# A change to a kernel

A Trainium2 kernel in Tile. Each change is traced through the code before it is run; then its result is given, and at the end why.

## The inputs

From the reference program:

~~~python
D_MODEL = 1024
BATCH = 1
SEQ = 2048
DEPTH = 1
PLE_DIM = 256
MLA_HEADS = 4
QK_NOPE_DIM = 128
QK_ROPE_DIM = 64
QK_HEAD_DIM = QK_NOPE_DIM + QK_ROPE_DIM
V_HEAD_DIM = 128
Q_LORA_RANK = 256
KV_LORA_RANK = 128
ROPE_THETA = 10000.0
MLA_WIDTH = MLA_HEADS * V_HEAD_DIM
Q_BLOCK = 128
MLSTM_HEADS = 4
MLSTM_HEAD_DIM = 128
MLSTM_WIDTH = MLSTM_HEADS * MLSTM_HEAD_DIM
CONV_WIDTH = 4
CHUNK = 64
D_MIX = MLA_WIDTH + MLSTM_WIDTH
IN_SIZES = (Q_LORA_RANK, KV_LORA_RANK, QK_ROPE_DIM, MLSTM_WIDTH, MLSTM_WIDTH, MLSTM_WIDTH, MLSTM_WIDTH, MLSTM_HEADS, MLSTM_HEADS)
D_IN = sum(IN_SIZES)
D_FF = ((8 * D_MODEL + 3 * 256 - 1) // (3 * 256)) * 256
EPS = 1e-6
kernel_name = "hymba_mla_mlstm_layer"
_drawn_inputs = setup_inputs
def setup_inputs(seed: int = 0) -> dict:
    key = jax.random.key(seed)
    ks = jax.random.split(key, 26)
    f32 = jnp.float32
    def nrm(k, shape, scale):
        return jax.random.normal(k, shape, f32) * scale
    def gain(k, shape):
        return 1.0 + 0.05 * jax.random.normal(k, shape, f32)
    L = DEPTH
    x = nrm(ks[0], (BATCH, SEQ, D_MODEL), 1.0)
    p = nrm(ks[1], (DEPTH, BATCH, SEQ, PLE_DIM), 1.0)
    offset = jax.random.randint(ks[2], (BATCH, 1), 0, 1024, dtype=jnp.int32)
    positions = (offset + jnp.arange(SEQ, dtype=jnp.int32)[None, :]).astype(jnp.int32)
    return {
        "x": x,
        "p": p,
        "positions": positions,
        "attn_pre_norm": gain(ks[3], (L, D_MODEL)),
        "attn_post_norm": gain(ks[4], (L, D_MODEL)),
        "w_in": nrm(ks[5], (L, D_MODEL, D_IN), D_MODEL ** -0.5),
        "q_norm": gain(ks[6], (L, Q_LORA_RANK)),
        "kv_norm": gain(ks[7], (L, KV_LORA_RANK)),
        "w_uq": nrm(ks[8], (L, Q_LORA_RANK, MLA_HEADS * QK_HEAD_DIM), Q_LORA_RANK ** -0.5),
        "w_ukv": nrm(ks[9], (L, KV_LORA_RANK, MLA_HEADS * (QK_NOPE_DIM + V_HEAD_DIM)), KV_LORA_RANK ** -0.5),
        "conv_w": nrm(ks[10], (L, CONV_WIDTH, 2 * MLSTM_WIDTH), CONV_WIDTH ** -0.5),
        "conv_b": nrm(ks[11], (L, 2 * MLSTM_WIDTH), 0.02),
        "gate_bias_i": nrm(ks[12], (L, MLSTM_HEADS), 0.1),
        "gate_bias_f": 3.0 + nrm(ks[13], (L, MLSTM_HEADS), 0.5),
        "mlstm_norm": gain(ks[14], (L, MLSTM_WIDTH)),
        "w_out": nrm(ks[15], (L, D_MIX, D_MODEL), D_MIX ** -0.5),
        "ffn_pre_norm": gain(ks[16], (L, D_MODEL)),
        "ffn_post_norm": gain(ks[17], (L, D_MODEL)),
        "w_gate": nrm(ks[18], (L, D_MODEL, D_FF), D_MODEL ** -0.5),
        "w_up": nrm(ks[19], (L, D_MODEL, D_FF), D_MODEL ** -0.5),
        "w_down": nrm(ks[20], (L, D_FF, D_MODEL), D_FF ** -0.5),
        "w_ple_proj": nrm(ks[21], (L, PLE_DIM, D_MODEL), PLE_DIM ** -0.5),
        "w_ple_gate": nrm(ks[22], (L, D_MODEL, D_MODEL), D_MODEL ** -0.5),
    }
def setup_inputs(seed=0):
    import zlib
    import numpy as np
    out = dict(_drawn_inputs(seed))
    spreads = {}
    factors = {'q_norm': 7.204,
     'kv_norm': 4.168,
     'conv_b': 28.607,
     'gate_bias_i': 200.0,
     'gate_bias_f': 30.832,
     'mlstm_norm': 8.0}
    for name, (base, spread) in spreads.items():
        noise = np.random.default_rng([zlib.crc32(name.encode()), seed]).standard_normal(out[name].shape)
        drawn = base * np.exp(spread * noise) if base else spread * noise
        out[name] = __import__('jax').numpy.asarray(drawn.astype(out[name].dtype))
    for name, factor in factors.items():
        out[name] = (out[name] * factor).astype(out[name].dtype)
    return out
~~~

## The kernel

This version passes the check below. Parts that the changes do not touch are left out, as marked.

~~~python
import math
from contextlib import ExitStack
import concourse.bass as bass
import concourse.tile as tile
from concourse import mybir
F32 = mybir.dt.float32
F32R = mybir.dt.float32r
I32 = mybir.dt.int32
AF = mybir.ActivationFunctionType
ALU = mybir.AluOpType
AX = mybir.AxisListType
PSUM = bass.MemoryType.PSUM
DRAM = bass.MemoryType.DRAM
P = 128
D = 1024
T = 2048
TB = 512
NB = T // TB
KD = D // P
DFF = 2816
KF = DFF // P
PLE = 256
H = 4
EPS = 1e-6
QK_SCALE = 192.0 ** -0.5
DH_SCALE = 128.0 ** -0.5
NEG = -1e30
MAGIC_RSQRT = float(0x5F3759DF)
MAGIC_ROUND = 12582912.0
def two_pi_parts():
    import numpy as np
    from fractions import Fraction
    pi = Fraction("3.14159265358979323846264338327950288419716939937510582097494459")
    rest, parts = 2 * pi, []
    for _ in range(6):
        e = math.floor(math.log2(float(rest)))
        step = Fraction(2) ** (e - 10)
        part = (rest // step) * step
        parts.append(float(part))
        rest -= part
    return parts
class Layer:
    def __init__(self, ctx, tc, a):
        self.ctx, self.tc, self.nc, self.a = ctx, tc, tc.nc, a
        self.later, self.soon, self.side = [], [], []
    def pool(self, stack, name, bufs=1, space=None):
        kw = {} if space is None else {"space": space}
        return stack.enter_context(self.tc.tile_pool(name=name, bufs=bufs, reuse_waits="tile", **kw))
    def setup(self):
# ... lines 50 to 52 left out
        def const(name, shape):
            t = c.tile(shape, F32, name=name)
            nc.scalar.dma_start(out=t, in_=a[name])
            return t
# ... lines 57 to 59 left out
        self.convp = const("convp", [P, 40])
        self.ones = c.tile([P, P], F32, name="ones")
        nc.vector.memset(self.ones, 1.0)
        R = H * T // P
        self.cols = c.tile([P, 3, R], F32, name="g_cols")
        self.dec = c.tile([P, R], F32, name="g_dec")
        self.rmean = {}
        for n in (1024, 256, 128):
            self.rmean[n] = c.tile([P, 1], F32, name=f"rmean{n}")
# ... lines 69 to 72 left out
        self.qk = [dt([8, P, 2 * TB], F32, name=f"qk{i}") for i in range(2)]
# ... lines 74 to 86 left out
        self.h2 = [dt([KD, P, TB], F32, name=f"h2_{b}") for b in range(NB)]
    def tt(self, eng, out, x, y, op):
        (self.nc.gpsimd if eng == "pool" else self.nc.vector).tensor_tensor(out=out, in0=x, in1=y, op=op)
    def split(self, src, hi, lo, hi_eng="act", lo_eng="dve"):
        if hi_eng == "act":
            self.nc.scalar.copy(out=hi, in_=src)
        else:
            self.nc.vector.tensor_copy(out=hi, in_=src)
        self.tt(lo_eng, lo, src, hi.bitcast(F32), ALU.subtract)
    def mm3(self, out, w, x, start, stop):
        mm = self.nc.tensor.matmul
        mm(out, w[0], x[0], start=start, stop=False)
        mm(out, w[0], x[1], start=False, stop=False)
        mm(out, w[1], x[0], start=False, stop=stop)
    def rsqrt(self, pool, name, m, shape):
        v = self.nc.vector
        y = pool.tile(shape, F32, name=name + "_y", bufs=2)
        b = pool.tile(shape, F32, name=name + "_b", bufs=2)
        v.tensor_scalar(y.bitcast(I32), m.bitcast(I32), -0.5, MAGIC_RSQRT, ALU.mult, ALU.add)
        for _ in range(3):
            v.tensor_tensor(b, y, y, ALU.mult)
            v.scalar_tensor_tensor(b, b, -0.5, m, ALU.mult, ALU.mult)
            v.scalar_tensor_tensor(y, b, 1.5, y, ALU.add, ALU.mult)
        return y
    def rms_begin(self, pool, acc, n, name="nrm"):
        nc = self.nc
        st = self.aux()
        for j in range(4):
            nc.tensor.matmul(st[:, j:j + 1], acc[:, j * P:(j + 1) * P], self.rmean[n], start=True, stop=True)
        m = pool.tile([P, 4], F32, name=name + "_m", bufs=2)
        nc.vector.tensor_scalar(m, st[:, 0:4], EPS, None, ALU.add)
        return self.rsqrt(pool, name, m, [P, 4])
    def rms_diag(self, pool, y):
        dg = pool.tile([P, TB], F32, name="ct", bufs=self.ct_bufs).rearrange("p (a b) -> p a b", a=4)
        self.nc.vector.tensor_tensor(dg, self.ident.unsqueeze(1).broadcast_to([P, 4, P]),
                                     y.unsqueeze(2).broadcast_to([P, 4, P]), ALU.mult)
        return dg
    def rms_end(self, pool, y, dg=None):
        nc = self.nc
        if dg is None:
            dg = self.rms_diag(pool, y)
        rb = self.aux()
        nc.tensor.matmul(rb, self.ones, dg.rearrange("p a b -> p (a b)"), start=True, stop=True)
        r = pool.tile([P, TB], F32, name="nrm_r", bufs=2)
        nc.scalar.copy(out=r, in_=rb)
        return r
    def rms_later(self, acc, n, then):
        def begin():
            y = self.rms_begin(self.g, acc, n)
            def diag():
                dg = self.rms_diag(self.g, y)
                self.soon.append(lambda: then(self.rms_end(self.g, y, dg)))
            self.later.append(diag)
        self.later.append(begin)
    def run_later(self):
        todo, self.later = self.later, []
        for f in todo:
            f()
    def run_soon(self):
        todo, self.soon = self.soon, []
        for f in todo:
            f()
    def behind(self):
        return self.tc.issue_after(self.nc.cur_bb.bb.instructions[-1])
    def tick(self):
        if self.side:
            self.side.pop(0)()
    def bank(self):
        return self.ps.tile([P, TB], F32, name="ps")
    def aux(self):
        return self.psx.tile([P, TB], F32, name="psx")
    def square_sum(self, acc, src, first, eng="pool", tag="sq"):
        nc, g = self.nc, self.g
        if first:
            nc.scalar.activation(out=acc, in_=src, func=AF.Square)
            return
        sq = g.tile([P, TB], F32, name=tag, bufs=self.sq_bufs if tag == "sq" else 2)
        nc.scalar.activation(out=sq, in_=src, func=AF.Square)
        self.tt(eng, acc, acc, sq, ALU.add)
    def acc_tile(self):
        return self.g.tile([P, TB], F32, name="acc", bufs=self.acc_bufs)
    def load(self, src, alt=False):
        name, n = ("ct", self.ct_bufs) if alt else ("ld", self.ld_bufs)
        t = self.g.tile([P, TB], F32, name=name, bufs=n)
        self.nc.sync.dma_start(out=t, in_=src)
        return t
    def x_pair(self, src, lo_eng="dve"):
        g = self.g
        hi = g.tile([P, TB], F32R, name="xh", bufs=28)
        lo = g.tile([P, TB], F32R, name="xl", bufs=28)
        self.split(src, hi, lo, "act", lo_eng)
        return hi, lo
    def w_pair(self, src, n=TB, lo_eng="dve"):
        g = self.g
        hi = g.tile([P, TB], F32R, name="wh", bufs=self.w_bufs)
        lo = g.tile([P, TB], F32R, name="wl", bufs=self.w_bufs)
        self.split(src[:, :n], hi[:, :n], lo[:, :n], "act", lo_eng)
        return hi, lo
    def w_load(self, src, n=TB):
        t = self.g.tile([P, TB], F32, name="wr", bufs=self.wr_bufs)
        self.nc.sync.dma_start(out=t[:, :n], in_=src)
        return t
    def x_ops(self, get):
        g, tt = self.g, self.tt
        ops = [[] for _ in range(7)]
        for kk in range(4):
            b11, b12 = get(kk, 0), get(kk, 1)
            b21, b22 = get(4 + kk, 0), get(4 + kk, 1)
            t1 = g.tile([P, TB], F32, name="tt", bufs=2)
            t2 = g.tile([P, TB], F32, name="tt", bufs=2)
            ops[0].append(self.x_pair(b11, "pool"))
            tt("dve", t1, b12, b11, ALU.subtract)
            tt("dve", t2, b22, t1, ALU.subtract)
            ops[1].append(self.x_pair(t2, "pool"))
            ops[2].append(self.x_pair(b21, "pool"))
            tt("dve", b12, b22, b12, ALU.subtract)
            ops[3].append(self.x_pair(b12, "dve"))
            ops[4].append(self.x_pair(t1, "pool"))
            tt("dve", b21, t2, b21, ALU.subtract)
            ops[5].append(self.x_pair(b21, "dve"))
            ops[6].append(self.x_pair(b22, "pool"))
        return ops
    def w_ops(self, w1, w2):
        g, tt = self.g, self.tt
        a11, a12 = self.w_load(w1[:, 0:512]), self.w_load(w1[:, 512:1024])
        a21, a22 = self.w_load(w2[:, 0:512]), self.w_load(w2[:, 512:1024])
        def tmp():
            return g.tile([P, TB], F32, name="st", bufs=2)
        s1, s2 = tmp(), tmp()
        tt("pool", s1, a21, a22, ALU.add)
        o0 = self.w_pair(a11, lo_eng="pool")
        tt("dve", s2, s1, a11, ALU.subtract)
        o1 = self.w_pair(s2)
        o2 = self.w_pair(a12, lo_eng="pool")
        tt("pool", a21, a11, a21, ALU.subtract)
        o3 = self.w_pair(a21)
        o4 = self.w_pair(s1)
        o5 = self.w_pair(a22, lo_eng="pool")
        tt("dve", a12, a12, s2, ALU.subtract)
        o6 = self.w_pair(a12)
        return [o0, o1, o2, o3, o4, o5, o6]
    def strassen(self, xo, pairs, emit):
        nc, g, tt = self.nc, self.g, self.tt
        def ct():
            return g.tile([P, TB], F32, name="ct", bufs=self.ct_bufs)
        def prod(ps, w, x, kk, start, stop):
            s = slice(kk * P, (kk + 1) * P)
            self.mm3(ps, (w[0][:, s], w[1][:, s]), x[kk], start, stop)
        n = len(pairs)
        for j, (w1, w2) in enumerate(pairs):
            wo = self.w_ops(w1, w2)
            ps = [self.bank() for _ in range(7)]
            if j in (0, n - 1):
                for kk in range(4):
                    for i in range(7):
                        prod(ps[i], wo[i], xo[i], kk, kk == 0, kk == 3)
                        if i in (1, 3, 5):
                            with self.behind():
                                self.tick()
                    with self.behind():
                        if kk == 2:
                            self.run_soon()
                        if kk == 1:
                            self.run_later()
            else:
                for i in range(7):
                    for kk in range(4):
                        prod(ps[i], wo[i], xo[i], kk, kk == 0, kk == 3)
                    with self.behind():
                        self.tick()
                        if i in (1, 5):
                            self.run_soon()
                        if i == 3:
                            self.run_later()
            with self.behind():
                self.run_soon()
                self.run_later()
            p1, p6, p2, p7, p5, p4, p3 = ps
            c1, u2, c2, u3, c5, c22 = (ct() for _ in range(6))
            nc.scalar.copy(out=c1, in_=p1)
            tt("dve", u2, p6, c1, ALU.add)
            nc.scalar.copy(out=c2, in_=p2)
            tt("pool", c1, c2, c1, ALU.add)
            emit(j, 0, 0, c1)
            tt("dve", u3, p7, u2, ALU.add)
            nc.scalar.copy(out=c5, in_=p5)
            tt("dve", c22, p5, u3, ALU.add)
            emit(j, 1, 1, c22)
            tt("dve", u3, u3, p4, ALU.subtract)
            emit(j, 1, 0, u3)
            tt("pool", u2, c5, u2, ALU.add)
            tt("dve", u2, p3, u2, ALU.add)
            emit(j, 0, 1, u2)
    def phase1(self):
        nc, a, V = self.nc, self.a, self.vecs
        st = ExitStack()
        with st:
            g = self.g = self.pool(st, "inp")
            self.ps = self.pool(st, "ps", bufs=7, space=PSUM)
            self.psx = self.pool(st, "psx", bufs=1, space=PSUM)
            self.ld_bufs, self.w_bufs, self.ct_bufs = 5, 7, 8
            self.wr_bufs, self.acc_bufs, self.sq_bufs = 4, 2, 1
            self.acc_l, self.y_l = {}, {}
            x0, rs = self.lead()
            def ops(get):
                def unit(k, t):
                    x = get(k, t)
                    nc.vector.scalar_tensor_tensor(x, x, V[:, k:k + 1], rs[t], ALU.mult, ALU.mult)
                    return x
                return self.x_ops(unit)
            def next_x(k, t, alt=False):
                return self.load(a["xT"][k, :, (2 + t) * TB:(3 + t) * TB], alt)
            ys = {}
            def next_stats():
                for t in range(2):
                    acc = self.acc_tile()
                    for k in range(KD):
                        self.square_sum(acc, next_x(k, t), k == 0, "pool" if k % 2 else "dve")
                        yield
                    self.later.append(lambda t=t, acc=acc: ys.__setitem__(t, self.rms_begin(g, acc, 1024, "ys")))
            self.side = list(self.rope_steps())
            halo = self.project(0, ops(lambda k, t: x0[k, t]), None, next_stats())
            while 1 not in ys:
                self.run_soon()
                self.run_later()
            lat = self.query_latents(0)
            rs = [self.rms_end(g, ys[t]) for t in range(2)]
            self.queries(0, lat)
            xo = ops(lambda k, t: next_x(k, t, k % 2))
            self.project(1, xo, halo, None)
            self.queries(1, self.query_latents(1))
    def lead(self):
        nc, a, g, V = self.nc, self.a, self.g, self.vecs
        w, n = {}, 4
        def weight(i, o):
            raw = self.w_load(a["w_in"][i][:, o * 512:(o + 1) * 512])
            if (i, o) == (3, 1):
                hi, lo = (g.tile([P, TB], F32R, name="ct", bufs=self.ct_bufs) for _ in range(2))
                self.split(raw, hi, lo, "act", "pool")
                return hi, lo
            return self.w_pair(raw, lo_eng="pool" if i % 2 else "dve")
        def tl(name, dt=F32):
            return g.tile([P, TB], dt, name=name, bufs=self.ld_bufs if name == "ld" else 28)
# ... lines 330 to 334 left out
        ps, acc, y = {}, {}, {}
        def arrive(t, k):
            x = x0[k, t]
            nc.sync.dma_start(out=x, in_=a["xT"][k, :, t * TB:(t + 1) * TB])
            if k == 0:
                acc[t] = g.tile([P, TB], F32, name="ct", bufs=self.ct_bufs)
            self.square_sum(acc[t], x, k == 0, "dve" if t else "pool", "cv")
        def begin(t):
            y[t] = self.rms_begin(g, acc[t], 1024)
            y[t] = y[t], self.rms_diag(g, y[t])
        def end(t):
            rs[t] = self.rms_end(g, *y[t])
        def finish(t):
            for i in (2, 3, 0, 1):
                c = g.tile([P, TB], F32, name="ct", bufs=self.ct_bufs)
                nc.vector.tensor_tensor(c, ps[t][i], rs[t], ALU.mult)
                self.latent(0, i, t, c)
        todo = {(1, 1): lambda: (end(0), finish(0)), (1, 3): lambda: begin(1), (1, 5): lambda: end(1)}
        for t in range(2):
# ... lines 354 to 358 left out
            for k in range(KD):
# ... lines 360 to 365 left out
                for i in range(n):
                    if t == 0 and k % 4 == 0:
                        w[i, k // 4] = weight(i, k // 4)
                    s = slice(k % 4 * P, (k % 4 + 1) * P)
                    wi = w[i, k // 4]
                    self.mm3(ps[t][i], (wi[0][:, s], wi[1][:, s]), (hi, lo), k == 0, k == KD - 1)
                todo.get((t, k), lambda: None)()
        self.run_later()
        finish(1)
        return x0, rs
    def latent(self, tb, i, t, c):
        nc = self.nc
        b = 2 * tb + t
        if i == 3:
            nc.sync.dma_start(out=self.kg[:, b * TB:(b + 1) * TB], in_=c[:72])
            return
        nc.sync.dma_start(out=self.lat_raw[b][i], in_=c)
        kind = "kv" if i == 2 else "q"
        first = (b, kind) not in self.acc_l
        if first:
            self.acc_l[b, kind] = self.acc_tile()
        acc = self.acc_l[b, kind]
        self.square_sum(acc, c, first)
        if i == 2 or not first:
            def begin():
                self.y_l[b, kind] = self.rms_begin(self.g, acc, 128 if i == 2 else 256, "y" + kind)
            self.later.append(begin)
    def put(self, ps, dst, shape=None):
        c = self.g.tile([P, TB], F32, name="ct", bufs=self.ct_bufs)
        self.nc.scalar.copy(out=c, in_=ps)
        self.nc.sync.dma_start(out=dst, in_=c if shape is None else c.rearrange("p (j d) -> p j d", j=shape))
    def keys_values(self, tb):
        nc, a, g, V = self.nc, self.a, self.g, self.vecs
        st = {}
        def normalise(t):
            b = 2 * tb + t
            if t == 0:
                for z in range(2):
                    st[z] = g.tile([P, 2 * TB + 3], F32R, name="raw", bufs=2)
            x = self.load(self.lat_raw[b][2])
            r = self.rms_end(g, self.y_l[b, "kv"], st["d", t])
            nc.vector.scalar_tensor_tensor(x, x, V[:, 10:11], r, ALU.mult, ALU.mult)
            s = slice(t * TB, (t + 1) * TB)
            self.split(x, st[0][:, s], st[1][:, s])
        def diag(t):
            st["d", t] = self.rms_diag(g, self.y_l[2 * tb + t, "kv"])
        def weight(c0):
            raw = g.tile([P, TB], F32, name="ld", bufs=self.ld_bufs)
            nc.sync.dma_start(out=raw[:, :256], in_=a["w_ukv"][:, c0:c0 + 256])
            t = g.tile([P, TB], F32R, name="cv", bufs=2)
            hi, lo = t[:, :256], t[:, 256:]
            self.split(raw[:, :256], hi, lo)
            st["w", c0] = hi, lo
        def k_step(hh, i, t):
            w = st["w", hh * 256]
            s, x = slice(i * P, (i + 1) * P), slice(t * TB, (t + 1) * TB)
            ps = self.aux()
            self.mm3(ps, (w[0][:, s], w[1][:, s]), (st[0][:, x], st[1][:, x]), True, True)
            self.put(ps, self.k_n[2 * tb + t][2 * hh + i])
        def v_step(hh, t, jj):
            w = st["w", 512 + hh * 256]
            ps = self.aux()
            for j in range(2):
                s = slice(t * TB + (2 * jj + j) * P, t * TB + (2 * jj + j + 1) * P)
                self.mm3(ps[:, j * 256:(j + 1) * 256], (st[0][:, s], st[1][:, s]), w, True, True)
            dst = self.v_n[2 * tb + t][2 * jj:2 * jj + 2, :, hh * 256:(hh + 1) * 256]
            self.put(ps, dst.rearrange("j p d -> p j d"), 2)
        steps = [lambda: (diag(0), diag(1), weight(0)), lambda: normalise(0), lambda: (normalise(1), weight(512))]
        for hh in range(2):
            for c0 in (hh * 256, 512 + hh * 256):
                for x in range(2):
                    for y in range(2):
                        f = k_step if c0 < 512 else v_step
                        after = {256: 768}.get(c0) if (x, y) == (0, 0) else {0: 256}.get(c0) if (x, y) == (1, 1) else None
                        steps.append(lambda f=f, hh=hh, x=x, y=y, w=after: (f(hh, x, y), w and weight(w)))
        return steps
    def query_latents(self, tb):
        nc, g, V = self.nc, self.g, self.vecs
        lat = []
        for t in range(2):
# ... lines 446 to 448 left out
            for i in range(2):
# ... lines 450 to 453 left out
                else:
                    tags = ("tt", "st") if t else ("cv", "acc")
                    hi, lo = (g.tile([P, TB], F32R, name=tag, bufs=2) for tag in tags)
                    self.split(x, hi, lo, "act", "pool")
                    lat[t].append((hi, lo))
        return lat
    def queries(self, tb, lat):
        nc, a, g = self.nc, self.a, self.g
        for i0 in (2, 0, 1):
            w = self.w_pair(self.w_load(a["w_uq"][:, i0 * 512:(i0 + 1) * 512]), lo_eng="pool")
            for t in range(2):
# ... lines 465 to 476 left out
                if i0 == 2:
                    cs, sn = self.angles(b)
                    for z, (x, y, op) in enumerate(((0, 1, ALU.subtract), (1, 0, ALU.add))):
                        t1 = g.tile([P, TB], F32, name="ct", bufs=self.ct_bufs)
                        t2 = g.tile([P, TB], F32, name="ct", bufs=self.ct_bufs)
                        nc.vector.tensor_tensor(t1, rot[x], cs, ALU.mult)
                        nc.vector.tensor_tensor(t2, rot[y], sn, ALU.mult)
                        nc.gpsimd.tensor_tensor(t1, t1, t2, op)
                        nc.sync.dma_start(out=self.q_r[b][z], in_=t1)
                    self.rope_key(b, cs, sn)
    def angles(self, b):
        out = []
        for z in range(2):
            t = self.g.tile([P, TB], F32, name="ld", bufs=self.ld_bufs)
            for j in range(4):
                self.nc.sync.dma_start(out=t[32 * j:32 * j + 32, :], in_=self.cs[z, 32 * b:32 * b + 32, :])
            out.append(t)
        return out
    def rope_key(self, b, cs, sn):
        nc = self.nc
        tok = slice(b * TB, (b + 1) * TB)
        kc, ks = (self.g.tile([P, TB], F32, name="ld", bufs=self.ld_bufs) for _ in range(2))
        nc.sync.dma_start(out=kc[0:64], in_=self.kg[0:64, tok])
        nc.sync.dma_start(out=ks[0:32], in_=self.kg[32:64, tok])
        nc.sync.dma_start(out=ks[32:64], in_=self.kg[0:32, tok])
        nc.vector.tensor_tensor(kc[0:64], kc[0:64], cs[0:64], ALU.mult)
        nc.gpsimd.tensor_tensor(ks[0:64], ks[0:64], sn[0:64], ALU.mult)
        nc.vector.tensor_tensor(kc[0:32], kc[0:32], ks[0:32], ALU.subtract)
        nc.vector.tensor_tensor(kc[32:64], kc[32:64], ks[32:64], ALU.add)
        nc.sync.dma_start(out=self.k_r[b], in_=kc[0:64])
    def project(self, tb, xo, halo, stats):
        nc, a, g, V = self.nc, self.a, self.g, self.vecs
        T2 = 2 * TB
        new_halo = g.tile([P, 8, 3], F32, name="halo", bufs=2)
        raws = {}
        order = [(12, 13)] + [(4 + 2 * i, 5 + 2 * i) for i in range(4)] + [(14, 15), (16, 17), (18, 19)]
        if tb == 1:
            order = [(2, 3), (0, 1)] + order
        def emit(j, n, t, c):
            i = order[j][n]
            at = i, t
            b = 2 * tb + t
            if tb == 1 and at == (4, 0):
                self.gates()
            if stats is not None and (n, t) != (0, 1):
                next(stats, None)
            if i < 4:
                self.latent(tb, i, t, c)
            elif i < 12:
                i -= 4
                if i not in raws:
                    raws[i] = [g.tile([P, T2 + 3], F32, name="raw", bufs=2), 0]
                    raw = raws[i][0]
                    if tb == 0:
                        nc.gpsimd.memset(raw[:, 0:3], 0.0)
                    else:
                        nc.gpsimd.tensor_copy(out=raw[:, 0:3], in_=halo[:, i, :])
                raw = raws[i][0]
                nc.scalar.copy(out=raw[:, 3 + t * TB:3 + (t + 1) * TB], in_=c)
                raws[i][1] += 1
                if raws[i][1] == 2:
                    nc.gpsimd.tensor_copy(out=new_halo[:, i, :], in_=raw[:, T2:T2 + 3])
                    cw = self.convp[:, 5 * i:5 * i + 5]
                    for o in (0, TB):
                        cv = g.tile([P, TB], F32, name="cv", bufs=2)
                        nc.scalar.activation(out=cv, in_=raw[:, o:o + TB], func=AF.Identity,
                                             scale=cw[:, 0:1], bias=cw[:, 4:5])
                        for k in range(1, 4):
                            nc.vector.scalar_tensor_tensor(cv, raw[:, o + k:o + k + TB], cw[:, k:k + 1], cv,
                                                           ALU.mult, ALU.add)
                        nc.scalar.activation(out=cv, in_=cv, func=AF.Silu)
                        nc.sync.dma_start(out=self.qk[tb][i, :, o:o + TB], in_=cv)
                if at == (10, 1):
                    self.side += 9 * [lambda: None] + self.keys_values(tb)
            elif i < 16:
                nc.sync.dma_start(out=self.vT[tb][i - 12, :, t * TB:(t + 1) * TB], in_=c)
            else:
                h = i - 16
                nc.scalar.activation(out=c, in_=c, func=AF.Sigmoid)
                nc.gpsimd.tensor_tensor(c, c, V[:, 11 + h:12 + h].broadcast_to([P, TB]), ALU.mult)
                nc.sync.dma_start(out=self.so[tb][h, :, t * TB:(t + 1) * TB], in_=c)
        w = a["w_in"]
        self.strassen(xo, [(w[p], w[q]) for p, q in order], emit)
        while self.side:
            self.tick()
        return new_halo
    def rope_steps(self):
        nc, a, g = self.nc, self.a, self.g
        v, stt, ts, tt = nc.vector, nc.vector.scalar_tensor_tensor, nc.vector.tensor_scalar, nc.vector.tensor_tensor
        c2 = two_pi_parts()
        f = math.factorial
        m = {}
        self.cs = self.dram.tile([2, P, TB], F32, name="cs")
        def load():
            ropec = m["ropec"] = g.tile([P, 1], F32, name="ropec")
            nc.scalar.dma_start(out=ropec, in_=a["ropec"])
            t = [g.tile([P, 2 * TB + 3], F32, name="raw", bufs=2) for _ in range(2)]
            r, k, kl, kh = (t[i // 2][:, i % 2 * TB:(i % 2 + 1) * TB] for i in range(4))
            pos = g.tile([P, TB], I32, name="acc", bufs=self.acc_bufs)
            for b in range(NB):
                nc.scalar.dma_start(out=pos[32 * b:32 * b + 32, :],
                                    in_=a["positions"][b * TB:(b + 1) * TB].partition_broadcast(32))
            v.tensor_copy(out=r, in_=pos)
            ts(r, r, ropec[:, 0:1], None, ALU.mult)
            m["t"] = r, k, kl, kh
        def turns():
            r, k, kl, kh = m["t"]
            ts(k, r, 1.0 / (2.0 * math.pi), MAGIC_ROUND, ALU.mult, ALU.add)
            ts(k, k, MAGIC_ROUND, None, ALU.subtract)
            v.tensor_copy(out=kh.bitcast(F32R), in_=k)
            tt(kl, k, kh, ALU.subtract)
        def reduce(parts):
            r, k, kl, kh = m["t"]
            for c in parts:
                stt(r, kh, -c, r, ALU.mult, ALU.add)
                stt(r, kl, -c, r, ALU.mult, ALU.add)
        def square():
            h, co, s, z = m["t"]
            ts(h, h, 0.5, None, ALU.mult)
            tt(z, h, h, ALU.mult)
            ts(s, z, 1.0 / f(13), None, ALU.mult)
            ts(co, z, 1.0 / f(12), None, ALU.mult)
        def series(w, coefs):
            h, co, s, z = m["t"]
            x = co if w else s
            for d, sg in coefs:
                stt(x, x, sg / f(d), z, ALU.add, ALU.mult)
        def last():
            h, co, s, z = m["t"]
            stt(s, s, 1.0, h, ALU.add, ALU.mult)
            ts(co, co, 1.0, None, ALU.add)
            stt(h, s, 2.0, co, ALU.mult, ALU.mult)
            stt(z, s, -2.0, s, ALU.mult, ALU.mult)
            ts(z, z, 1.0, None, ALU.add)
            nc.scalar.dma_start(out=self.cs[0], in_=z)
            nc.scalar.dma_start(out=self.cs[1], in_=h)
# ... lines 613 to 615 left out
    def phase2(self):
        nc, a = self.nc, self.a
        st = ExitStack()
        with st:
# ... lines 620 to 624 left out
            self.Cst = mp.tile([P, H, 130], F32, name="Cst", bufs=2)
            nc.vector.memset(self.Cst, 0.0)
            self.mask2 = mp.tile([P, P], F32, name="mask2")
            nc.sync.dma_start(out=self.mask2, in_=a["mask_sl"])
            self.vaug = []
            for i in range(3):
                t = mp.tile([P, H, 130], F32, name=f"vaug{i}")
# ... lines 632 to 634 left out
    def gates(self):
        nc, a, gp = self.nc, self.a, self.g
        v, act = nc.vector, nc.scalar.activation
        NC = T // P
        R = H * NC
        def g(name, shape=(R, P)):
            return gp.tile(list(shape), F32, name="g_" + name, bufs=1)
        rows = []
        for _ in range(2):
            x = gp.tile([P, 4, P], F32, name="ct", bufs=self.ct_bufs)
# ... lines 645 to 647 left out
        self.rd = self.dram.tile([2, R, P], F32, name="g_rd")
# ... lines 649 to 663 left out
        ag = self.dram.tile([2, R], F32, name="g_ag")
# ... lines 665 to 676 left out
        md = self.dram.tile([3, R], F32, name="g_md")
# ... lines 678 to 697 left out
    def mlstm(self, gi):
        nc, mp = self.nc, self.mp
        v, mm = nc.vector, nc.tensor.matmul
        NC = T // P
        half, o2 = divmod(gi * 256, 2 * TB)
        b, off = divmod(gi * 256, TB)
        def bank():
            return self.psM.tile([P, TB], F32, name="ps_m")
        qk = mp.tile([P, 8, 256], F32, name="qk", bufs=2)
        nc.sync.dma_start(out=qk, in_=self.qk[half].rearrange("i p t -> p i t")[:, :, o2:o2 + 256])
        so = mp.tile([P, H, 256], F32, name="so", bufs=1)
        nc.sync.dma_start(out=so, in_=self.so[half].rearrange("h p t -> p h t")[:, :, o2:o2 + 256])
        vt = mp.tile([P, H, 256], F32, name="vt", bufs=1)
        nc.sync.dma_start(out=vt, in_=self.vT[half].rearrange("h p t -> p h t")[:, :, o2:o2 + 256])
        hb = mp.tile([P, 2, H, P], F32, name="hb", bufs=1)
        ss = mp.tile([P, 8], F32, name="ss", bufs=2)
        for cc in range(2):
# ... lines 715 to 722 left out
            mxb = mp.tile([P, H, P], F32, name="mxb", bufs=2)
            inb = mp.tile([P, H, P], F32, name="inb", bufs=2)
# ... lines 725 to 738 left out
            kw = mp.tile([P, H, P], F32, name="kw", bufs=1)
            v.tensor_tensor(kw, k_ps.rearrange("p (h l) -> p h l", l=P), cols[1].broadcast_to([P, H, P]), ALU.mult)
            Cn = mp.tile([P, H, 130], F32, name="Cst", bufs=2)
            dn = mp.tile([P, H], F32, name="dn", bufs=2)
# ... lines 743 to 763 left out
            for h in range(H):
                sq = mp.tile([P, P], F32, name="hsq", bufs=2)
                nc.scalar.activation(out=sq, in_=hb[:, cc, h], func=AF.Square, accum_out=ss[:, 4 * cc + h:4 * cc + h + 1])
            self.Cst = Cn
        m = mp.tile([P, 8], F32, name="hm", bufs=2)
# ... lines 769 to 772 left out
        o = mp.tile([P, H, 256], F32, name="mo", bufs=1)
# ... lines 774 to 780 left out
    def attention(self, st):
        nc, a = self.nc, self.a
        ap = self.ap = self.pool(st, "attn")
        self.identr = ap.tile([P, P], F32R, name="identr")
        nc.vector.tensor_copy(out=self.identr, in_=self.ident)
        mraw = ap.tile([P, 384], F32, name="mraw")
        nc.sync.dma_start(out=mraw, in_=a["mask_qk"])
        self.mask = ap.tile([P, 384], F32R, name="mask")
        nc.vector.tensor_copy(out=self.mask, in_=mraw)
        self.pz = []
        for s in range(2):
            t = ap.tile([P, 2, 256], F32R, name=f"pz{s}")
# ... lines 793 to 795 left out
        for h in range(H):
            self.kn, self.vn = [], []
            for qb in range(NB):
                self.kn.append(self.fetch(self.k_n[qb][h], "kn", 6))
                self.vn.append(self.fetch(self.v_n[qb][:, :, h * P:(h + 1) * P].rearrange("t p d -> p t d"), "vn", 6))
                if h == 0:
                    raw = ap.tile([P, TB], F32, name="araw", bufs=3)
                    for z in range(2):
                        nc.sync.dma_start(out=raw[64 * z:64 * z + 64], in_=self.k_r[qb])
                    hi, lo = (ap.tile([P, TB], F32R, name=f"kr{s}_{qb}") for s in range(2))
# ... lines 806 to 810 left out
    def fetch(self, src, name, bufs):
        ap = self.ap
        raw = ap.tile([P, TB], F32, name="araw", bufs=3)
        if len(src.shape) == 3:
            self.nc.sync.dma_start(out=raw.rearrange("p (t d) -> p t d", d=P), in_=src)
        else:
            self.nc.sync.dma_start(out=raw, in_=src)
        hi = ap.tile([P, TB], F32R, name=name + "h", bufs=bufs)
        lo = ap.tile([P, TB], F32R, name=name + "l", bufs=bufs)
        self.split(raw, hi, lo, "act", "pool")
        return hi, lo
    def attend(self, h, qb):
# ... lines 823 to 826 left out
        raw = ap.tile([P, TB], F32, name="araw", bufs=3)
        for z in range(4):
            nc.sync.dma_start(out=raw[32 * z:32 * z + 32], in_=self.q_r[qb][z % 2, 32 * h:32 * h + 32])
        qr = ap.tile([P, TB], F32R, name="qr", bufs=2)
        nc.scalar.copy(out=qr, in_=raw)
        nc.gpsimd.tensor_tensor(qr[64:128], raw[64:128], qr[64:128].bitcast(F32), ALU.subtract)
        nch = qb + 1
        mx = ap.tile([P, 4, nch], F32, name=f"mx{nch}", bufs=2)
        sm = ap.tile([P, 4, nch], F32, name=f"sm{nch}", bufs=2)
        pt = {}
        for j in range(4):
            qs = slice(j * P, (j + 1) * P)
            for c in range(nch):
# ... lines 840 to 842 left out
                s_ps = self.psS.tile([P, TB], F32, name="ps_s")
# ... lines 844 to 855 left out
                p = pt[j, c] = ap.tile([P, TB], F32, name="p", bufs=22)
                nc.scalar.activation(out=p[:, :w], in_=s_ps[:, :w], func=AF.Exp,
                                     bias=mx[:, j, c:c + 1], accum_out=sm[:, j, c:c + 1])
        fac = ap.tile([P, 4, nch], F32, name=f"fac{nch}", bufs=2)
        if nch == 1:
            v.reciprocal(fac, sm)
        else:
            rs = ap.tile([P, 4], F32, name="rs", bufs=2)
            mn = ap.tile([P, 4], F32, name="mn", bufs=2)
# ... lines 865 to 879 left out
        o_ps = self.psO.tile([P, TB], F32, name="ps_o")
        nkt = 4 * qb + 4
        for kt in range(nkt):
            j0 = max(0, kt - 4 * qb)
            t_ps = self.psT.tile([P, TB], F32, name="ps_t")
# ... lines 885 to 891 left out
            else:
                th = ap.tile([P, TB], F32R, name="pth", bufs=3)
                tl = ap.tile([P, TB], F32R, name="ptl", bufs=3)
# ... lines 895 to 900 left out
        o = ap.tile([P, TB], F32, name="ao", bufs=2)
        nc.scalar.copy(out=o, in_=o_ps)
        nc.sync.dma_start(out=self.mix[qb][h], in_=o)
    def phase3(self):
        nc, a, V = self.nc, self.a, self.vecs
        st = ExitStack()
        with st:
# ... lines 908 to 913 left out
            self.h2_done = 0
            def linear(xo, w, nt, tb, dst, accs, copy_eng="act"):
                for t in range(2):
                    accs[2 * tb + t] = self.acc_tile()
                seen = set()
                def emit(j, n, t, c):
                    b = 2 * tb + t
                    nc.sync.dma_start(out=dst[b][2 * j + n], in_=c)
                    self.square_sum(accs[b], c, b not in seen)
                    seen.add(b)
                self.strassen(xo, [(w[2 * j], w[2 * j + 1]) for j in range(nt // 2)], emit)
# ... lines 925 to 938 left out
            def make_f(b, r):
                for n in range(KD):
                    x = self.load(self.h1[b][n])
                    nc.vector.scalar_tensor_tensor(x, x, V[:, 24 + n:25 + n], r, ALU.mult, ALU.mult)
                    nc.sync.dma_start(out=self.f[b][n], in_=x)
                f_done.append(b)
# ... lines 945 to 950 left out
                def get(k, t):
                    b = 2 * tb + t
                    x = self.load(self.h1[b][k], k % 2)
                    nc.vector.scalar_tensor_tensor(x, x, V[:, 24 + k:25 + k], r[t], ALU.mult, ALU.mult)
                    return x
# ... lines 956 to 966 left out
            for b in range(NB):
                xs = [self.x_pair(self.load(self.hf[b][k]), "pool" if k % 3 == 0 else "dve") for k in range(KF)]
                acc = self.acc_tile()
                for n in range(KD):
# ... lines 971 to 982 left out
                    y = g.tile([P, TB], F32, name="ct", bufs=self.ct_bufs)
# ... lines 984 to 992 left out
    def second_norm(self, b, r):
        nc, V = self.nc, self.vecs
        for n in range(KD):
            y, h = self.load(self.y2[b][n]), self.load(self.h1[b][n])
            nc.vector.scalar_tensor_tensor(y, y, V[:, 32 + n:33 + n], r, ALU.mult, ALU.mult)
            nc.gpsimd.tensor_tensor(y, y, h, ALU.add)
            nc.sync.dma_start(out=self.h2[b][n], in_=y)
        self.h2_done = b + 1
    def gate_up(self, tb, xo):
        nc, a, g = self.nc, self.a, self.g
        sil, up = {}, {}
        def emit(j, n, t, c):
            if n == 0:
                nc.scalar.activation(out=c, in_=c, func=AF.Silu)
                sil[t] = c
            else:
                up[t] = c
            if t in sil and t in up:
                s = sil.pop(t)
                self.tt("pool" if t else "dve", s, up.pop(t), s, ALU.mult)
                nc.sync.dma_start(out=self.hf[2 * tb + t][j], in_=s)
        self.strassen(xo, [(a["w_gate"][j], a["w_up"][j]) for j in range(KF)], emit)
    def embed(self, tb, xo):
        nc, a, g = self.nc, self.a, self.g
        pp = []
        for t in range(2):
            for k in range(2):
                x = self.load(a["pT"][k, :, (2 * tb + t) * TB:(2 * tb + t + 1) * TB])
                hi = g.tile([P, TB], F32R, name="acc", bufs=self.acc_bufs)
                lo = g.tile([P, TB], F32R, name="ppl", bufs=4)
                self.split(x, hi, lo, "act", "pool")
                pp.append((hi, lo))
        wp = {}
        def emit(j, n, t, c):
            i = 2 * j + n
            b = 2 * tb + t
            if j not in wp:
                wp.clear()
                wp[j] = self.w_pair(self.w_load(a["w_ple_proj"][:, j * 512:(j + 1) * 512]))
            w = wp[j]
            ps = self.aux()
            for k in range(2):
                s = slice((2 * n + k) * P, (2 * n + k + 1) * P)
                self.mm3(ps, (w[0][:, s], w[1][:, s]), pp[2 * t + k], k == 0, k == 1)
            nc.scalar.activation(out=c, in_=c, func=AF.Sigmoid)
            nc.vector.tensor_tensor(c, ps, c, ALU.mult)
            if i < 4 and t == 1:
                nc.vector.tensor_tensor(c, c, self.load(self.h2[b][i]), ALU.add)
            else:
                hi, lo = xo[0][i] if i < 4 else xo[6 if t else 2][i - 4]
                nc.vector.tensor_tensor(c, c, hi.bitcast(F32), ALU.add)
                nc.gpsimd.tensor_tensor(c, c, lo.bitcast(F32), ALU.add)
            nc.sync.dma_start(out=a["outT"][i, :, b * TB:(b + 1) * TB], in_=c)
        w = a["w_ple_gate"]
        self.strassen(xo, [(w[2 * j], w[2 * j + 1]) for j in range(KD // 2)], emit)
def layer(tc, a, phases=3):
    with ExitStack() as ctx:
        k = Layer(ctx, tc, a)
        k.setup()
        for i in range(1, phases + 1):
            getattr(k, f"phase{i}")()
        return k
def layout(inp):
# ... lines 1056 to 1059 left out
    def tiles(w):
        K, N = w.shape
        return w.reshape(K // P, P, N // P, P).transpose(2, 1, 0, 3).reshape(N // P, P, K)
# ... lines 1063 to 1090 left out
    cw = np.concatenate([n["conv_w"][0], n["conv_b"][0][None]], axis=0)
# ... lines 1092 to 1094 left out
    a["ropec"] = f(np.tile(inv, 4)[:, None])
# ... lines 1096 to 1101 left out
def kernel(**inputs):
# ... lines 1103 to 1108 left out
    for name, v in arrays.items():
        aps[name] = nc.dram_tensor(name, v.shape, mybir.dt.from_np(v.dtype), kind="ExternalInput").ap()
    aps["outT"] = nc.dram_tensor("outT", (KD, P, T), F32, kind="ExternalOutput").ap()
# ... lines 1112 to 1117 left out
~~~

## The check

Each version is built for the chip and then run in the instruction-level simulator with its race detector on. The run must end, and the outputs must be finite and agree with the reference within bounds. A version can fail by a data race, a semaphore race, a deadlock, NaN or inf, wrong values, a read of memory that it has not written, or a refusal by the build. The simulator fills memory that was never written with NaN and refuses most reads of bytes that still belong to an earlier tile. Tile gives a tile its slot at its first write; tiles of one tag take their slots in the order in which the code first writes them, while other ready work may be reordered; a deadlock over slots is found when the kernel is built.

## Change 1, to the kernel above

~~~diff
--- before.py
+++ after.py
@@ -225,7 +225,7 @@
         tt("dve", a12, a12, s2, ALU.subtract)
         o6 = self.w_pair(a12)
         return [o0, o1, o2, o3, o4, o5, o6]
-    def strassen(self, xo, pairs, emit):
+    def strassen(self, xo, pairs, emit, place=None):
         nc, g, tt = self.nc, self.g, self.tt
         def ct():
             return g.tile([P, TB], F32, name="ct", bufs=self.ct_bufs)
@@ -266,17 +266,17 @@
             nc.scalar.copy(out=c1, in_=p1)
             tt("dve", u2, p6, c1, ALU.add)
             nc.scalar.copy(out=c2, in_=p2)
-            tt("pool", c1, c2, c1, ALU.add)
-            emit(j, 0, 0, c1)
             tt("dve", u3, p7, u2, ALU.add)
             nc.scalar.copy(out=c5, in_=p5)
-            tt("dve", c22, p5, u3, ALU.add)
-            emit(j, 1, 1, c22)
-            tt("dve", u3, u3, p4, ALU.subtract)
-            emit(j, 1, 0, u3)
-            tt("pool", u2, c5, u2, ALU.add)
-            tt("dve", u2, p3, u2, ALU.add)
-            emit(j, 0, 1, u2)
+            for n, t, x, y, op, eng, own in ((0, 0, c2, c1, ALU.add, "pool", c1), (1, 1, p5, u3, ALU.add, "dve", c22),
+                                             (1, 0, u3, p4, ALU.subtract, "dve", u3), (0, 1, p3, u2, ALU.add, "dve", u2)):
+                if n == 0 and t == 1:
+                    tt("pool", u2, c5, u2, ALU.add)
+                out = place and place(j, n, t)
+                if out is None:
+                    out = own
+                tt(eng, out, x, y, op)
+                emit(j, n, t, out)
     def phase1(self):
         nc, a, V = self.nc, self.a, self.vecs
         st = ExitStack()
@@ -399,14 +399,11 @@
         st = {}
         def normalise(t):
             b = 2 * tb + t
-            if t == 0:
-                for z in range(2):
-                    st[z] = g.tile([P, 2 * TB + 3], F32R, name="raw", bufs=2)
+            hi, lo = st[t] = [g.tile([P, TB + 3], F32R, name="raw", bufs=4)[:, :TB] for _ in range(2)]
             x = self.load(self.lat_raw[b][2])
             r = self.rms_end(g, self.y_l[b, "kv"], st["d", t])
             nc.vector.scalar_tensor_tensor(x, x, V[:, 10:11], r, ALU.mult, ALU.mult)
-            s = slice(t * TB, (t + 1) * TB)
-            self.split(x, st[0][:, s], st[1][:, s])
+            self.split(x, hi, lo)
         def diag(t):
             st["d", t] = self.rms_diag(g, self.y_l[2 * tb + t, "kv"])
         def weight(c0):
@@ -418,16 +415,16 @@
             st["w", c0] = hi, lo
         def k_step(hh, i, t):
             w = st["w", hh * 256]
-            s, x = slice(i * P, (i + 1) * P), slice(t * TB, (t + 1) * TB)
+            s = slice(i * P, (i + 1) * P)
             ps = self.aux()
-            self.mm3(ps, (w[0][:, s], w[1][:, s]), (st[0][:, x], st[1][:, x]), True, True)
+            self.mm3(ps, (w[0][:, s], w[1][:, s]), st[t], True, True)
             self.put(ps, self.k_n[2 * tb + t][2 * hh + i])
         def v_step(hh, t, jj):
             w = st["w", 512 + hh * 256]
             ps = self.aux()
             for j in range(2):
-                s = slice(t * TB + (2 * jj + j) * P, t * TB + (2 * jj + j + 1) * P)
-                self.mm3(ps[:, j * 256:(j + 1) * 256], (st[0][:, s], st[1][:, s]), w, True, True)
+                s = slice((2 * jj + j) * P, (2 * jj + j + 1) * P)
+                self.mm3(ps[:, j * 256:(j + 1) * 256], (st[t][0][:, s], st[t][1][:, s]), w, True, True)
             dst = self.v_n[2 * tb + t][2 * jj:2 * jj + 2, :, hh * 256:(hh + 1) * 256]
             self.put(ps, dst.rearrange("j p d -> p j d"), 2)
         steps = [lambda: (diag(0), diag(1), weight(0)), lambda: normalise(0), lambda: (normalise(1), weight(512))]
@@ -507,11 +504,29 @@
     def project(self, tb, xo, halo, stats):
         nc, a, g, V = self.nc, self.a, self.g, self.vecs
         T2 = 2 * TB
-        new_halo = g.tile([P, 8, 3], F32, name="halo", bufs=2)
-        raws = {}
+        new_halo = g.tile([P, 8, 3], F32, name="halo", bufs=3)
+        raws, inner = {}, g.tile([P, 8, 3], F32, name="halo", bufs=3)
         order = [(12, 13)] + [(4 + 2 * i, 5 + 2 * i) for i in range(4)] + [(14, 15), (16, 17), (18, 19)]
         if tb == 1:
             order = [(2, 3), (0, 1)] + order
+        def place(j, n, t):
+            i = order[j][n] - 4
+            if 0 <= i < 8:
+                raws[i, t] = g.tile([P, TB + 3], F32, name="raw", bufs=4)
+                return raws[i, t][:, 3:]
+        def conv(i, t):
+            raw = raws.pop((i, t))
+            if t or tb:
+                nc.gpsimd.tensor_copy(out=raw[:, 0:3], in_=(inner if t else halo)[:, i, :])
+            else:
+                nc.gpsimd.memset(raw[:, 0:3], 0.0)
+            cw = self.convp[:, 5 * i:5 * i + 5]
+            cv = g.tile([P, TB], F32, name="cv", bufs=2)
+            nc.scalar.activation(out=cv, in_=raw[:, 0:TB], func=AF.Identity, scale=cw[:, 0:1], bias=cw[:, 4:5])
+            for k in range(1, 4):
+                nc.vector.scalar_tensor_tensor(cv, raw[:, k:k + TB], cw[:, k:k + 1], cv, ALU.mult, ALU.add)
+            nc.scalar.activation(out=cv, in_=cv, func=AF.Silu)
+            nc.sync.dma_start(out=self.qk[tb][i, :, t * TB:(t + 1) * TB], in_=cv)
         def emit(j, n, t, c):
             i = order[j][n]
             at = i, t
@@ -524,28 +539,10 @@
                 self.latent(tb, i, t, c)
             elif i < 12:
                 i -= 4
-                if i not in raws:
-                    raws[i] = [g.tile([P, T2 + 3], F32, name="raw", bufs=2), 0]
-                    raw = raws[i][0]
-                    if tb == 0:
-                        nc.gpsimd.memset(raw[:, 0:3], 0.0)
-                    else:
-                        nc.gpsimd.tensor_copy(out=raw[:, 0:3], in_=halo[:, i, :])
-                raw = raws[i][0]
-                nc.scalar.copy(out=raw[:, 3 + t * TB:3 + (t + 1) * TB], in_=c)
-                raws[i][1] += 1
-                if raws[i][1] == 2:
-                    nc.gpsimd.tensor_copy(out=new_halo[:, i, :], in_=raw[:, T2:T2 + 3])
-                    cw = self.convp[:, 5 * i:5 * i + 5]
-                    for o in (0, TB):
-                        cv = g.tile([P, TB], F32, name="cv", bufs=2)
-                        nc.scalar.activation(out=cv, in_=raw[:, o:o + TB], func=AF.Identity,
-                                             scale=cw[:, 0:1], bias=cw[:, 4:5])
-                        for k in range(1, 4):
-                            nc.vector.scalar_tensor_tensor(cv, raw[:, o + k:o + k + TB], cw[:, k:k + 1], cv,
-                                                           ALU.mult, ALU.add)
-                        nc.scalar.activation(out=cv, in_=cv, func=AF.Silu)
-                        nc.sync.dma_start(out=self.qk[tb][i, :, o:o + TB], in_=cv)
+                nc.gpsimd.tensor_copy(out=(new_halo if t else inner)[:, i, :], in_=raws[i, t][:, TB:TB + 3])
+                for h in range(2):
+                    if (i, h) in raws and (not h or (i, 0) not in raws):
+                        conv(i, h)
                 if at == (10, 1):
                     self.side += 9 * [lambda: None] + self.keys_values(tb)
             elif i < 16:
@@ -556,7 +553,7 @@
                 nc.gpsimd.tensor_tensor(c, c, V[:, 11 + h:12 + h].broadcast_to([P, TB]), ALU.mult)
                 nc.sync.dma_start(out=self.so[tb][h, :, t * TB:(t + 1) * TB], in_=c)
         w = a["w_in"]
-        self.strassen(xo, [(w[p], w[q]) for p, q in order], emit)
+        self.strassen(xo, [(w[p], w[q]) for p, q in order], emit, place)
         while self.side:
             self.tick()
         return new_halo
@@ -570,8 +567,7 @@
         def load():
             ropec = m["ropec"] = g.tile([P, 1], F32, name="ropec")
             nc.scalar.dma_start(out=ropec, in_=a["ropec"])
-            t = [g.tile([P, 2 * TB + 3], F32, name="raw", bufs=2) for _ in range(2)]
-            r, k, kl, kh = (t[i // 2][:, i % 2 * TB:(i % 2 + 1) * TB] for i in range(4))
+            r, k, kl, kh = (g.tile([P, TB + 3], F32, name="raw", bufs=4)[:, :TB] for _ in range(4))
             pos = g.tile([P, TB], I32, name="acc", bufs=self.acc_bufs)
             for b in range(NB):
                 nc.scalar.dma_start(out=pos[32 * b:32 * b + 32, :],
~~~

### Trace

1. The diff, hunk by hunk.
- `strassen` takes `place`; the four output adds become a loop over (n, t) = (0,0), (1,1), (1,0), (0,1). Each may write to a placed tile instead of the `ct` tiles c1, c22, u3, u2. PSUM banks p1..p7 stay the inputs.
- `keys_values.normalise`: two F32R `raw` tiles of [P, 515] per t, cut to 512 columns, bufs=4, instead of two [P, 1027] tiles.
- `k_step` and `v_step`: indices now go into `st[t]`.
- `project`: `halo` bufs 2 to 3; a new tile `inner` [P, 8, 3]; new closures `place` and `conv`.
- `emit`: the raw copy and the convolution are replaced by a copy of the last 3 columns and a two-trip loop that calls `conv`.
- `project` passes `place` to `strassen`.
- `rope_steps.load`: four `raw` tiles of 515 columns in place of two of 1027.

2. Space. `raw` goes from 2 × 1027 × 4 = 8216 bytes to 4 × 515 × 4 = 8240 bytes. `halo` gains 96 bytes. Padding may add a little. The pool total cannot be formed because parts are unprinted, and the growth is small.

3. Does the reordered output arithmetic still give the same four sums? c1 = p1, u2 = p6 + c1, c2 = p2, u3 = p7 + u2, c5 = p5. Then the loop gives c2 + c1; p5 + u3; u3 − p4; u2 = c5 + u2 followed by p3 + u2. The moved `u3` add reads u2 before the pool add changes u2. With a placed output, u3 keeps its old value, which nobody reads later. The formulas are unchanged.

4. Are the new operands legal? The (0,0) add runs on GpSimd with c2, c1 and `raw[:, 3:]`, all in SBUF. The other three run on Vector with at most one PSUM input each, as the Trainium skill requires (a second PSUM input would be read as zeros). `raw[:, 3:]` is 512 columns wide, starts at byte 12 and is 4-byte aligned. Shapes match [P, 512].

5. `place` for other channels: orders 12 to 19 give i = 8 to 15, and orders 0 to 3 give negative i. Both return None, so `own` is used. When (1,1) is placed, c22 is never written and claims no slot, since a slot comes with the first write.

6. `keys_values`: `st[t]` is a two-element list with integer keys 0 and 1; the other keys are tuples, so nothing collides. `mm3` indexes x[0] and x[1], which a list allows. In `v_step`, jj = 1, j = 1 gives columns 384 to 512, inside 512. Both normalise(0) and normalise(1) come before the first `k_step`. All values are written before they are read.

7. Could the `raw` ring of four deadlock? In a trip for channels 0 and 1, the tiles are (0,0), (1,1), (1,0), (0,1), each placed and then passed to `emit`. The rope tiles take all four slots, as the two larger tiles took both before; the list of rope steps is partly unprinted. `keys_values` tiles are requested after `at == (10, 1)`, and that branch runs after the `conv` calls of the last channel, so no placed raw tile is still waiting for an unissued conv. No cycle appears in the printed lines.

8. `conv` takes its left border from `(inner if t else halo)[:, i, :]`. Is `inner[:, i, :]` always written before a t = 1 conv reads it? Its only writer is `nc.gpsimd.tensor_copy(out=(new_halo if t else inner)[:, i, :], in_=raws[i, t][:, TB:TB + 3])` with t = 0. The calls of project(0), j = 1, order (4, 5), channels 0 and 1:
- (n, t) = (0,0): raws = {(0,0)}. Writes inner[:, 0, :]. h = 0: present, so conv(0, 0) runs; tb = 0 and t = 0 give the memset. raws is empty. h = 1: absent.
- (1,1): `place` makes raws = {(1,1)}. Writes new_halo[:, 1, :]. h = 0: (1,0) is absent. h = 1: (1,1) is present, and `(i, 0) not in raws` is true because (1,0) has not been placed yet. conv(1, 1) runs. It reads inner[:, 1, :].
- (1,0): writes inner[:, 1, :] only now, then conv(1, 0).
- (0,1): writes new_halo[:, 0, :]; (0,0) was popped, so conv(0, 1) reads inner[:, 0, :], written earlier.

9. Does anything else keep conv(1, 1) waiting? The test treats "not in raws" as "already convolved", but it also holds for "not yet placed". Scheduling cannot repair it: the read is traced before the write, so the later write is ordered after the read as write-after-read. The line in the old code, `if raws[i][1] == 2`, held the convolution until both halves had arrived; that guard is gone.

10. What lies in those bytes? `inner` owns its slot since the write of inner[:, 0, :]. The 12 bytes per partition of channel 1 were written by no instruction. `new_halo` and `inner` are both live in project(0), so they occupy different slots, and these are the first two `halo` tiles. Whether other earlier memory once covered the bytes depends on unprinted setup lines; this kernel has no write to them as part of `inner` either way. The GpSimd copy moves them to raw[:, 0:3], and conv reads them for its first output columns.

11. Middle and last trips: j = 2 does the same for channel 3, and j = 4, order (10, 11), for channel 7. Each odd channel fails. In project(1) the new `inner` repeats it with j = 3 to 6. The even channels are right. `halo` bufs 3: project(0) uses two slots and project(1) uses the third plus the one of the old `inner`, whose reads are over; the passed `halo` keeps its own slot.

12. `halo` for tb = 1 is new_halo of tb = 0, written for every channel at its t = 1 emission, before project(1) begins. That border is correct.

13. Weighing. The build has no visible reason to refuse, and no slot cycle appears. The fault of step 8 is certain on every schedule and is met at the first odd channel of project(0): the copy into raw[:, 0:3] reads three columns of `inner` that have not been written. The NaN filling would spread from there into `qk`, so a report of NaN is the close alternative, but the unwritten read comes first. The forecast is a failure by a read of memory never written.

Verdict before the run: it reads memory that it has not written, or goes out of bounds (chance of passing: 3 in 100).

### Result

The version read memory that it had not written, or went out of bounds.

~~~text
RuntimeError: Attempt to read data for sbuf tensor halo_799 (id: 182) accessed memory that's uninitialized
~~~

## Trying a fix

Step 8 of the trace already found this fault: `halo_799` is a tile of the `halo` name, read without a write, as `conv(1, 1)` does with `inner[:, 1, :]`. A repair must postpone the odd channels' t = 1 convolution until `emit` for (1,0) has written `inner`.

~~~diff
--- before.py
+++ after.py
@@ -542,5 +542,5 @@
                 nc.gpsimd.tensor_copy(out=(new_halo if t else inner)[:, i, :], in_=raws[i, t][:, TB:TB + 3])
                 for h in range(2):
-                    if (i, h) in raws and (not h or (i, 0) not in raws):
+                    if (i, h) in raws and (n, t) != (1, 1):
                         conv(i, h)
                 if at == (10, 1):
~~~

At (1,1) nothing is convolved; at (1,0) `inner` is written, then `conv(i, 0)` and `conv(i, 1)` run in that order. Even channels keep their order, and `halo` and `raw` counts stay. One `raw` tile now waits for the next output, so two of four are pending at most. The main remaining risk is slot order around unprinted users of `ct`, since c5 and u3 now precede `gates`. Numbers should match; a pass is likely. Chance of passing: 84 in 100.

The patched version passed the check.

The pass confirms that the unwritten read is gone and that no fault behind it shows; the patched version was not run on a chip. The patch cures the fault: `(n, t) != (1, 1)` puts the t = 0 write of `inner` before each t = 1 copy. It gives up only the odd channels' early t = 1 convolution and relies on the emission order of `strassen`. The forecast's risk about `ct` rested on left-out lines and did not come about.

## Why change 1 failed

The deciding rule is the check's: a GpSimd copy's read of memory that was never written is refused. It comes into play because the t = 1 border now lies in `inner`, a tile apart from the data, with its own writer. Before the change one `raw` tile held both halves, and the count of two arrivals kept the convolution back until the border columns lay beside the second half.

A chip would be harmed (not run): the border would be stale bytes, entering the first three outputs of the second 512 columns for every odd channel, in both `project` calls.

The trace in hindsight. The forecast of the trace was right, and steps 8, 9 and 11 decided it. The counts hold on a recount: 8216 and 8240 bytes for `raw`, 96 for a `halo` tile, j = 1 to 4 in `project(0)` and j = 3 to 6 in `project(1)`. The result settles the doubt of step 13 between NaN and an unwritten read. Step 7 left the rope list partly open because of left-out lines, step 2 formed no pool total, and step 10 left earlier use of the bytes open. The patched version keeps these `raw` and `halo` sizes and passed, so space and slot order held.

To carry over. When a change lets the halves of a channel be processed as they arrive, and one half needs a border saved from the other, run the real emission order for both members of a pair. Check that "absent from the dictionary" cannot also mean "not yet arrived".
